# A change to a kernel

A Trainium2 kernel in Tile. Each change is traced through the code before it is run; then its result is given, and at the end why.

## The inputs

From the reference program:

~~~python
D_MODEL = 1024
BATCH = 1
SEQ = 512
DEPTH = 1
MLSTM_HEADS = 4
MLSTM_HEAD_DIM = D_MODEL // 8
MLSTM_WIDTH = MLSTM_HEADS * MLSTM_HEAD_DIM
HGRN_HEADS = 4
HGRN_HEAD_DIM = D_MODEL // 8
HGRN_WIDTH = HGRN_HEADS * HGRN_HEAD_DIM
MIX_WIDTH = MLSTM_WIDTH + HGRN_WIDTH
CONV_WIDTH = 4
MLSTM_CHUNK = 64
HGRN_CHUNK = 16
D_FF = ((8 * D_MODEL // 3 + 255) // 256) * 256
FFN_RESIDUAL_WEIGHT = 0.5
EPS = 1e-6
N_MOD = 9
M_NEG = -1e30
PROJ_SPLITS = [MLSTM_WIDTH, MLSTM_WIDTH, MLSTM_WIDTH, MLSTM_WIDTH, 2 * MLSTM_HEADS,
               HGRN_WIDTH, HGRN_WIDTH, HGRN_WIDTH, HGRN_WIDTH]
PROJ_WIDTH = sum(PROJ_SPLITS)
PROJ_IDX = list(np.cumsum(PROJ_SPLITS)[:-1])
DEPTH_2 = 2
N_MIXERS = 2
D_FF_2 = 4 * D_MODEL
NORM_EPS = 1e-6
GLA_HEADS = 4
GLA_DK = D_MODEL // 2 // GLA_HEADS
GLA_DV = D_MODEL // GLA_HEADS
GLA_GATE_RANK = 16
GLA_TAU = 16.0
GLA_CHUNK = 64
GLA_IN = 2 * GLA_HEADS * GLA_DK + 2 * D_MODEL + GLA_GATE_RANK
DIFF_HEADS = 8
DIFF_DV = 2 * DIFF_DH
Q_BLOCK = 128
def setup_inputs(seed=0):
    out = dict(first_inputs(seed))
    for name, value in second_inputs(seed + 1).items():
        if name != "x":
            out[name + "_2"] = value
    return out
def setup_inputs(seed=0):
    import zlib
    import numpy as np
    out = dict(_drawn_inputs(seed))
    spreads = {}
    factors = {'ffn1_pre_g': 4.922,
     'ffn1_post_g': 6.568,
     'mix_pre_g': 2.886,
     'mix_post_g': 3.35,
     'mlstm_conv_b': 64.0,
     'mlstm_norm_g': 20.392,
     'hgrn_lb_logits': 2.69,
     'hgrn_norm_g': 4.793,
     'ffn2_pre_g': 5.425,
     'ffn2_post_g': 7.495,
     'gla_b_a_2': 4.99,
     'gla_b_r_2': 8.0,
     'gla_norm_g_2': 5.782,
     'diff_lambda_2': 2.817,
     'diff_subln_g_2': 6.263}
    for name, (base, spread) in spreads.items():
        noise = np.random.default_rng([zlib.crc32(name.encode()), seed]).standard_normal(out[name].shape)
        drawn = base * np.exp(spread * noise) if base else spread * noise
        out[name] = __import__('jax').numpy.asarray(drawn.astype(out[name].dtype))
    for name, factor in factors.items():
        out[name] = (out[name] * factor).astype(out[name].dtype)
    return out
~~~

## The kernel

This version passes the check below. Parts that the changes do not touch are left out, as marked.

~~~python
import math
from contextlib import ExitStack
import concourse.bass as bass
import concourse.tile as tile
from concourse import mybir
from concourse._compat import with_exitstack
from concourse.masks import make_identity
F32 = mybir.dt.float32
F32R = mybir.dt.float32r
I32 = mybir.dt.int32
U8 = mybir.dt.uint8
AF = mybir.ActivationFunctionType
ALU = mybir.AluOpType
AX = mybir.AxisListType
T = 512
D = 1024
KD = 8
EPS = 1e-6
NEG = -1e30
FULL = (0, T)
HALVES = ((0, 256), (256, 256))
NW = 7
NRAW = 2
NTMP = 5
@with_exitstack
def kernel_body(ctx: ExitStack, tc: tile.TileContext, a: dict, out: bass.AP, dbg=None):
    nc = tc.nc
    V, S, G, PE = nc.vector, nc.scalar, nc.gpsimd, nc.tensor
    const = ctx.enter_context(tc.tile_pool(name="const", bufs=1))
    wp = ctx.enter_context(tc.tile_pool(name="wp", bufs=NW))
    rawp = ctx.enter_context(tc.tile_pool(name="rawp", bufs=NRAW))
    tp = ctx.enter_context(tc.tile_pool(name="tp", bufs=1))
    pp = ctx.enter_context(tc.tile_pool(name="pp", bufs=1, space=bass.MemoryType.PSUM))
    def ps(tag="pt"):
        return pp.tile([128, 512], F32, tag=tag, name=tag, bufs={"pj": 3, "pt": 2}.get(tag, 1))
    def sl(tag, dt=F32, w=512):
        return tp.tile([128, w], dt, tag=tag, name=tag, bufs=1)
    def tl(dt=F32):
        return tp.tile([128, 512], dt, tag="tmp", name="tmp", bufs=NTMP)
    def sm(w, tag="sm", bufs=6):
        return tp.tile([128, w], F32, tag=tag, name=tag, bufs=bufs)
    def ct(shape, name, dt=F32):
        return const.tile(shape, dt, tag=name, name=name)
    def chained():
        last = []
        def f(ins):
            if last:
                tc.add_manual_dep(ins.ins, last[-1].ins.name,
                                  mybir.DependencyInfo(mybir.DependencyClass.NoSync, mybir.DependencyReason.DATA),
                                  reason="psum accumulation order")
            last.append(ins)
        return f
    def dump(name, ap):
        if dbg and name in dbg:
            nc.sync.dma_start(dbg[name], ap)
    ident = ct([128, 128], "ident")
    make_identity(nc, ident)
    ones = ct([128, 128], "ones")
    V.memset(ones, 1.0)
    inv = {}
    for n in (1024, 256, 128):
        inv[n] = ct([128, 1], f"inv{n}")
        V.memset(inv[n], 1.0 / n)
    mhalf = ct([128, 4], "mhalf")
    V.memset(mhalf, -0.5)
    one_c = ones[:, 0:1]
    cols = {}
    rows = [
        ("c", a["c"], 8),
        ("ada_b1", a["ada_b"][:, 0:2048], 16),
        ("ffn1_pre_g", a["ffn1_pre_g"], 8),
        ("ada_b2", a["ada_b"][:, 2048:9216], 56),
        ("ffn1_post_g", a["ffn1_post_g"], 8),
        ("mix_pre_g", a["mix_pre_g"], 8),
        ("mix_post_g", a["mix_post_g"], 8),
        ("ffn2_pre_g", a["ffn2_pre_g"], 8),
        ("ffn2_post_g", a["ffn2_post_g"], 8),
        None,
        ("conv_w", a["mlstm_conv_w"], 32),
        ("conv_b", a["mlstm_conv_b"], 8),
        ("mnorm_g", a["mlstm_norm_g"], 4),
        ("lb", a["hgrn_lb_logits"], 8),
        ("hnorm_g", a["hgrn_norm_g"], 4),
        ("norm_g_2", a["norm_g_2"], 32),
        ("b_a", a["gla_b_a_2"], 4),
        ("b_r", a["gla_b_r_2"], 8),
        ("gla_g", a["gla_norm_g_2"], 2),
        ("subln_g", a["diff_subln_g_2"], 1),
        ("final_g", a["final_g_2"], 8),
        ("c_2", a["c_2"], 8),
        None,
        ("ada_b_2", a["ada_b_2"], 96),
        None,
    ]
    def flat(ap):
        r = len(ap.shape)
        if r == 1:
            return ap.rearrange("(r p) -> r p", p=128)
        names = "abcd"[: r - 1]
        return ap.rearrange(f"{' '.join(names)} (r p) -> ({' '.join(names)} r) p", p=128)
    stage, r0, pend = None, 0, []
    nst = 0
    for item in rows:
        if item is None:
            pt = ps()
            PE.transpose(pt[:, 0:r0], stage[0:r0, 0:128], ident[0:r0, 0:r0])
            ctile = ct([128, r0], f"cols{nst}")
            V.tensor_copy(ctile, pt[:, 0:r0])
            for n, s, k in pend:
                cols[n] = ctile[:, s:s + k]
            stage, r0, pend = None, 0, []
            nst += 1
            continue
        if stage is None:
            stage = sl(f"xb{nst}")
        n, ap, k = item
        S.dma_start(stage[r0:r0 + k, 0:128], flat(ap))
        pend.append((n, r0, k))
        r0 += k
    h = const.tile([128, KD, T], F32, tag="h", name="h")
    for j in range(4):
        xs = [sl(f"xb{4 + 2 * j}"), sl(f"xb{5 + 2 * j}")]
        for q in range(2):
            nc.sync.dma_start(xs[q], a["x"][0, j * 128:(j + 1) * 128, q * 512:(q + 1) * 512])
            pt = ps()
            for k in range(4):
                PE.transpose(pt[:, k * 128:(k + 1) * 128], xs[q][:, k * 128:(k + 1) * 128], ident)
            S.activation(h[:, q * 4:q * 4 + 4, j * 128:(j + 1) * 128],
                         pt.rearrange("p (k t) -> p k t", t=128), AF.Copy)
    silu_c = ct([128, 8], "silu_c")
    S.activation(silu_c, cols["c"], AF.Silu)
    silu_c2 = ct([128, 8], "silu_c2")
    S.activation(silu_c2, cols["c_2"], AF.Silu)
    mods = {}
    jobs = []
    def ada_steps(w, c0, sc, bias, name):
        st = {}
        def step(half, kk):
            if kk == 0:
                st["acc"] = tp.tile([128, 512], F32, tag="acc", name="acc", bufs=1)
            acc = st["acc"]
            raw = rawp.tile([128, 4, 512], F32, tag="raw", name="raw")
            nc.sync.dma_start(raw, w[kk * 512:(kk + 1) * 512, c0 + half * 512:c0 + half * 512 + 512]
                              .rearrange("(k p) f -> p k f", p=128))
            for k in range(4):
                col = sc[:, kk * 4 + k:kk * 4 + k + 1]
                if kk == 0 and k == 0:
                    V.tensor_scalar(acc, raw[:, 0, :], col, None, op0=ALU.mult)
                else:
                    V.scalar_tensor_tensor(acc, raw[:, k, :], col, acc, op0=ALU.mult, op1=ALU.add)
            if kk == 1:
                if half == 0:
                    st["r"] = ct([128, KD], name)
                p = ps("pj")
                for m in range(4):
                    PE.matmul(p[:, m:m + 1], lhsT=acc[:, m * 128:(m + 1) * 128], rhs=one_c, start=True, stop=True)
                V.tensor_tensor(st["r"][:, half * 4:half * 4 + 4], p[:, 0:4], bias[:, half * 4:half * 4 + 4], op=ALU.add)
                mods[name] = st["r"]
        return [lambda a=a, b=b: step(a, b) for a in range(2) for b in range(2)]
    def ada_now(*args):
        for f in ada_steps(*args):
            f()
        return mods[args[-1]]
    def bg(n=1):
        for _ in range(n):
            if jobs:
                jobs.pop(0)()
    def ada1(j):
        b = cols["ada_b1"][:, j * 8:j * 8 + 8] if j < 2 else cols["ada_b2"][:, (j - 2) * 8:(j - 1) * 8]
        return a["ada_w"][0], j * 1024, silu_c, b, f"mod{j}"
    def ada2(l, j):
        b = cols["ada_b_2"][:, (l * 6 + j) * 8:(l * 6 + j + 1) * 8]
        return a["ada_w_2"][l], j * 1024, silu_c2, b, f"mod{l}_{j}"
    def scale_col(sc, g, name):
        r = ct([128, KD], name)
        V.scalar_tensor_tensor(r, sc, 1.0, g, op0=ALU.add, op1=ALU.mult)
        return r
    def gain_col(g, post, f, name):
        r = ct([128, KD], name)
        V.scalar_tensor_tensor(r, g, f, post, op0=ALU.mult, op1=ALU.mult)
        return r
    def group(w, k0, kn, c0, cn, uc=128):
        raw = rawp.tile([128, kn, cn], F32, tag="raw", name="raw")
        nc.sync.dma_start(raw, w[k0 * 128:(k0 + kn) * 128, c0:c0 + cn].rearrange("(k p) c -> p k c", p=128))
        units = []
        for u in range(cn // uc):
            wt = wp.tile([128, 2, kn, uc], F32R, tag="w", name="w")
            src = raw[:, :, u * uc:(u + 1) * uc]
            S.activation(wt[:, 0], src, AF.Copy)
            V.tensor_tensor(wt[:, 1], src, wt[:, 0].bitcast(F32), op=ALU.subtract)
            units.append(wt)
        return units
    def group_k(w, k0, kn, c0, cn, uk):
        raw = rawp.tile([128, kn, cn], F32, tag="raw", name="raw")
        nc.sync.dma_start(raw, w[k0 * 128:(k0 + kn) * 128, c0:c0 + cn].rearrange("(k p) c -> p k c", p=128))
        units = []
        for u in range(kn // uk):
            wt = wp.tile([128, 2, uk, cn], F32R, tag="w", name="w")
            src = raw[:, u * uk:(u + 1) * uk, :]
            S.activation(wt[:, 0], src, AF.Copy)
            V.tensor_tensor(wt[:, 1], src, wt[:, 0].bitcast(F32), op=ALU.subtract)
            units.append(wt)
        return units
    def fm(p, wt, X, span, c=0):
        s, n = span
        kn = wt.shape[2]
        for k in range(kn):
            xh, xl = X[k]
            wh, wl = wt[:, 0, k, c:c + 128], wt[:, 1, k, c:c + 128]
            PE.matmul(p, lhsT=wh, rhs=xh[:, s:s + n], start=k == 0, stop=False)
            PE.matmul(p, lhsT=wh, rhs=xl[:, s:s + n], start=False, stop=False)
            PE.matmul(p, lhsT=wl, rhs=xh[:, s:s + n], start=False, stop=k == kn - 1)
    def tm(p, wts, X, blk):
        s = blk * 128
        n = 0
        for wt in wts:
            for k in range(wt.shape[2]):
                xh, xl = X[n]
                PE.matmul(p, lhsT=xh[:, s:s + 128], rhs=wt[:, 0, k, :], start=n == 0, stop=False)
                PE.matmul(p, lhsT=xh[:, s:s + 128], rhs=wt[:, 1, k, :], start=False, stop=False)
                PE.matmul(p, lhsT=xl[:, s:s + 128], rhs=wt[:, 0, k, :], start=False, stop=n == KD - 1)
                n += 1
    def pair(bank, i):
        return sl(f"{bank}{2 * i}", F32R), sl(f"{bank}{2 * i + 1}", F32R)
    def split(X, src, span=FULL):
        s, n = span
        S.activation(X[0][:, s:s + n], src, AF.Copy)
        V.tensor_tensor(X[1][:, s:s + n], src, X[0][:, s:s + n].bitcast(F32), op=ALU.subtract)
    def bcast(cols_, nb):
        dg = tl()
        for j in range(nb):
            V.tensor_scalar(dg[:, j * 128:(j + 1) * 128], ident, cols_[:, j:j + 1], None, op0=ALU.mult)
        rb = ps()
        for j in range(nb):
            PE.matmul(rb[:, j * 128:(j + 1) * 128], lhsT=ones, rhs=dg[:, j * 128:(j + 1) * 128], start=True, stop=True)
        return rb
    def tok_mean(src, nb, n):
        pt = ps()
        for j in range(nb):
            PE.matmul(pt[:, j:j + 1], lhsT=src[:, j * 128:(j + 1) * 128], rhs=inv[n], start=True, stop=True)
        return pt
    def rstd(src, nb, n):
        pt = tok_mean(src, nb, n)
        ms = sm(4)
        V.tensor_scalar(ms[:, 0:nb], pt[:, 0:nb], EPS, None, op0=ALU.add)
        r = sm(4)
        G.tensor_tensor(r[:, 0:nb], ms[:, 0:nb], mhalf[:, 0:nb], op=ALU.pow)
        return r
    def rbc(src, nb, n):
        return bcast(rstd(src, nb, n), nb)
    def sq_acc(acc, src, span, first):
        s, n = span
        if first:
            S.activation(acc[:, s:s + n], src, AF.Square)
        else:
            q = tl()
            S.activation(q[:, 0:n], src, AF.Square)
            V.tensor_tensor(acc[:, s:s + n], acc[:, s:s + n], q[:, 0:n], op=ALU.add)
    def modulate(X, A, sh, acc, span):
        s, n = span
        rb = rbc(acc[:, s:s + n], n // 128, 1024)
        for k in range(KD):
            u = tl()
            V.scalar_tensor_tensor(u[:, 0:n], h[:, k, s:s + n], A[:, k:k + 1], rb[:, 0:n], op0=ALU.mult, op1=ALU.mult)
            S.activation(X[k][0][:, s:s + n], u[:, 0:n], AF.Identity, bias=sh[:, k:k + 1])
            V.scalar_tensor_tensor(X[k][1][:, s:s + n], u[:, 0:n], sh[:, k:k + 1], X[k][0][:, s:s + n].bitcast(F32),
                                   op0=ALU.add, op1=ALU.subtract)
    def h_squares(acc, span):
        s, n = span
        for k in range(KD):
            sq_acc(acc, h[:, k, s:s + n], span, k == 0)
    def post_update(y, acc, Gc, span):
        s, n = span
        rb = rbc(acc[:, s:s + n], n // 128, 1024)
        for k in range(KD):
            t = tl()
            V.scalar_tensor_tensor(t[:, 0:n], y[k][:, s:s + n], Gc[:, k:k + 1], rb[:, 0:n], op0=ALU.mult, op1=ALU.mult)
            V.tensor_tensor(h[:, k, s:s + n], h[:, k, s:s + n], t[:, 0:n], op=ALU.add)
    def new_X(bank):
        return [pair(bank, k) for k in range(KD)]
    def ffn(X, w1, w2, wd, F, bank, done, end):
        nf = F // 128
        last = 4
        rest = nf - last
        np_ = -(-rest // 7)
        parts = [rest // np_ + (1 if i < rest % np_ else 0) for i in range(np_)] + [last]
        wgs = {}
        def hidden(f, span, hx):
            s, n = span
            i, c = divmod(f, 2)
            if i not in wgs:
                wgs[i] = (group(w1, 0, KD, i * 256, 256), group(w2, 0, KD, i * 256, 256) if w2 is not None else None)
            g1, g2 = wgs[i]
            p1 = ps("pj")
            fm(p1[:, 0:n], g1[c], X, span)
            t = tl()
            if w2 is not None:
                p2 = ps("pj")
                fm(p2[:, 0:n], g2[c], X, span)
                S.activation(t[:, 0:n], p1[:, 0:n], AF.Silu)
                V.tensor_tensor(t[:, 0:n], t[:, 0:n], p2[:, 0:n], op=ALU.mult)
                S.activation(hx[0][:, s:s + n], t[:, 0:n], AF.Copy)
            else:
                S.activation(t[:, 0:n], p1[:, 0:n], AF.Relu)
                S.activation(hx[0][:, s:s + n], t[:, 0:n], AF.Square)
                V.tensor_tensor(t[:, 0:n], t[:, 0:n], t[:, 0:n], op=ALU.mult)
            V.tensor_tensor(hx[1][:, s:s + n], t[:, 0:n], hx[0][:, s:s + n].bitcast(F32), op=ALU.subtract)
        f0 = 0
        for pi, P in enumerate(parts):
            hx = [pair(bank, (f0 + i) % 8) for i in range(P)]
            nsplit = 0
            if pi == 0:
                nsplit = 2 if w2 is not None else 6
                for span in HALVES:
                    for ff in range(nsplit):
                        hidden(ff, span, hx[ff])
            for ff in range(nsplit, P):
                hidden(f0 + ff, FULL, hx[ff])
                bg(2 if w2 is not None else 1)
            if pi == len(parts) - 1:
                wg = group(wd, f0, P, 0, 512, 256) + group(wd, f0, P, 512, 512, 256)
                for span in HALVES:
                    for m in range(KD):
                        p = ps("pj")
                        fm(p[:, 0:span[1]], wg[m // 2], hx, span, (m % 2) * 128)
                        done(m, p, span, pi == 0, True)
                    end(span)
            else:
                for m in range(KD):
                    if m % 2 == 0:
                        wg = group(wd, f0, P, m * 128, 256)
                    p = ps("pj")
                    fm(p, wg[m % 2], hx, FULL)
                    done(m, p, FULL, pi == 0, False)
            f0 += P
    def post_ffn(Gc, nextX, A, sh):
        y = [sl(f"o{m}") for m in range(KD)]
        acc = sl("ac")
        def done(m, p, span, first, final):
            s, n = span
            if first:
                S.activation(y[m][:, s:s + n], p[:, 0:n], AF.Copy)
            else:
                V.tensor_tensor(y[m][:, s:s + n], y[m][:, s:s + n], p[:, 0:n], op=ALU.add)
            if final:
                sq_acc(acc, y[m][:, s:s + n], span, m == 0)
        def end(span):
            post_update(y, acc, Gc(), span)
            h_squares(acc, span)
            modulate(nextX, A(), sh(), acc, span)
        return done, end
    def res_ffn(gate, nextX, A, sh):
        acc2 = sl("ac")
        def done(m, p, span, first, final):
            s, n = span
            V.scalar_tensor_tensor(h[:, m, s:s + n], p[:, 0:n], gate()[:, m:m + 1], h[:, m, s:s + n],
                                   op0=ALU.mult, op1=ALU.add)
            if final:
                sq_acc(acc2, h[:, m, s:s + n], span, m == 0)
        def end(span):
            if nextX is not None:
                modulate(nextX, A(), sh(), acc2, span)
        return done, end
    def out_proj(X, w, done, end):
        for m in range(KD):
            if m % 2 == 0:
                wg = group(w, 0, KD, m * 128, 256)
            p = ps("pj")
            fm(p, wg[m % 2], X, FULL)
            done(m, p, FULL, True, True)
        for span in HALVES:
            end(span)
    def tm_split(w, X, c0s, sink):
        wts = [group_k(w, 0, KD, c0, 256, 4) for c0 in c0s]
        for hv_ in range(2):
            for u, wt in enumerate(wts):
                for blk in (2 * hv_, 2 * hv_ + 1):
                    p = ps("pj")
                    tm(p[:, 0:256], wt, X, blk)
                    sink(u, blk, p[:, 0:256])
    def tm_full(w, X, c0, sink):
        wt = group_k(w, 0, 4, c0, 512, 2) + group_k(w, 4, 4, c0, 512, 2)
        for blk in range(4):
            p = ps("pj")
            tm(p, wt, X, blk)
            sink(blk, p)
    lazy = {}
    def lz(name, f):
        def g():
            if name not in lazy:
                lazy[name] = f()
            return lazy[name]
        return g
    sh1 = ada_now(*ada1(0))
    A1 = scale_col(ada_now(*ada1(1)), cols["ffn1_pre_g"], "A1")
    for j in range(2, 9):
        jobs += ada_steps(*ada1(j))
    for l in range(2):
        for j in (0, 1, 2, 3, 4, 5):
            jobs += ada_steps(*ada2(l, j))
    X = new_X("xa")
    acc0 = sl("ac")
    for span in HALVES:
        h_squares(acc0, span)
        modulate(X, A1, sh1, acc0, span)
    def mod(name):
        while name not in mods or len(jobs) % 4:
            bg()
        return mods[name]
    G1 = lz("G1", lambda: gain_col(mod("mod2"), cols["ffn1_post_g"], 0.5, "G1"))
    sh2 = lz("sh2", lambda: mod("mod3"))
    A2 = lz("A2", lambda: scale_col(mod("mod4"), cols["mix_pre_g"], "A2"))
    G2 = lz("G2", lambda: gain_col(mod("mod5"), cols["mix_post_g"], 1.0, "G2"))
    sh3 = lz("sh3", lambda: mod("mod6"))
    A3 = lz("A3", lambda: scale_col(mod("mod7"), cols["ffn2_pre_g"], "A3"))
    G3 = lz("G3", lambda: gain_col(mod("mod8"), cols["ffn2_post_g"], 0.5, "G3"))
    ng = cols["norm_g_2"]
    B = {}
    for l in range(2):
        for j, nm in enumerate(("sht", "sct", "gt", "shc", "scc", "gc")):
            B[l, nm] = lz(f"{nm}{l}", lambda l=l, j=j: mod(f"mod{l}_{j}"))
        B[l, "At"] = lz(f"At{l}", lambda l=l: scale_col(B[l, "sct"](), ng[:, l * 16:l * 16 + 8], f"At{l}"))
        B[l, "Ac"] = lz(f"Ac{l}", lambda l=l: scale_col(B[l, "scc"](), ng[:, l * 16 + 8:l * 16 + 16], f"Ac{l}"))
    PHASE(nc, "block 1: feed-forward 1")
    Xm = new_X("xa")
    done, end = post_ffn(G1, Xm, A2, sh2)
    ffn(X, a["ffn1_w_gate"][0], a["ffn1_w_up"][0], a["ffn1_w_down"][0], 2816, "xb", done, end)
    dump("h1", h)
    PHASE(nc, "block 1: mixer")
    rm = ct([128, T], "rm")
    V.memset(rm, 1.0)
    V.memset(rm.rearrange("p (c l) -> p c l", l=128)[:, :, 0:1], 0.0)
    lmask = {}
    for b in (1, 2, 4, 8, 16, 32, 64):
        nb = 64 // b
        m = tl()[:, 0:128].rearrange("p (a e b) -> p a e b", e=2, b=b)
        G.memset(m, 0.0)
        G.memset(m[:, :, 1, :], 1.0)
        G.affine_select(out=m, in_=m, pattern=[[-2 * b, nb], [0, 2], [0, b]], compare_op=ALU.is_ge, fill=0.0,
                        base=0, channel_multiplier=1)
        G.affine_select(out=m, in_=m, pattern=[[2 * b, nb], [0, 2], [0, b]], compare_op=ALU.is_ge, fill=0.0,
                        base=b - 1, channel_multiplier=-1)
        lmask[b] = ct([128, 128], f"lm{b}", U8)
        V.tensor_copy(lmask[b], m.rearrange("p a b c -> p (a b c)"))
    idm = ct([128, 128], "idm", U8)
    V.tensor_copy(idm, ident)
    Abuf = []
    for i in range(2):
        Abuf.append(ct([128, 512], f"A{i}"))
        G.memset(Abuf[i], 0.0)
    cneg = ct([128, 128], "cneg")
    G.memset(cneg, 0.0)
    G.affine_select(out=cneg, in_=cneg, pattern=[[1, 128]], compare_op=ALU.is_ge, fill=NEG, base=0,
                    channel_multiplier=-1)
    lbe = ct([128, 8], "lbe")
    V.tensor_tensor(lbe[:, 0:4], cols["lb"][:, 0:4], cols["lb"][:, 4:8], op=ALU.max)
    lbx = ct([128, 8], "lbx")
    V.tensor_tensor(lbx[:, 0:4], cols["lb"][:, 0:4], lbe[:, 0:4], op=ALU.subtract)
    V.tensor_tensor(lbx[:, 4:8], cols["lb"][:, 4:8], lbe[:, 0:4], op=ALU.subtract)
    S.activation(lbx, lbx, AF.Exp)
    V.tensor_tensor(lbe[:, 4:8], lbx[:, 0:4], lbx[:, 4:8], op=ALU.add)
    V.reciprocal(lbe[:, 4:8], lbe[:, 4:8])
    lb = ct([128, 4], "lbv")
    V.tensor_tensor(lb, lbx[:, 0:4], lbe[:, 4:8], op=ALU.mult)
    oml = ct([128, 4], "oml")
    V.tensor_scalar(oml, lb, -1.0, 1.0, op0=ALU.mult, op1=ALU.add)
    win = a["w_in"][0]
    hv = [sl(f"xb{i}") for i in range(4)]
    mv = [sl(f"xb{i}", w=520) for i in range(4, 8)]
    for blk in range(4):
        mva = mv[blk].rearrange("p (h c) -> p h c", c=130)
        V.memset(mva[:, :, 128:130], 1.0)
    def v_sink(u, blk, p):
        if u < 2:
            S.activation(hv[blk][:, u * 256:(u + 1) * 256], p, AF.Copy)
        else:
            S.activation(mv[blk].rearrange("p (h c) -> p h c", c=130)[:, (u - 2) * 2:(u - 2) * 2 + 2, 0:128],
                         p.rearrange("p (h c) -> p h c", c=128), AF.Copy)
    tm_split(win, Xm, (3080, 3336), v_sink)
    tm_split(win, Xm, (1024, 1280), lambda u, blk, p: v_sink(u + 2, blk, p))
    def proj2(c0, X=None, w=None):
        wt = group(win if w is None else w, 0, KD, c0, 256)
        r = []
        for c in range(2):
            p = ps("pj")
            fm(p, wt[c], Xm if X is None else X, FULL)
            r.append(p)
        return r
    def c4(t):
        return t.rearrange("p (c l) -> p c l", l=128)
    def scan_sum(dst, src):
        V.tensor_tensor_scan(dst, rm, src, 0.0, op0=ALU.mult, op1=ALU.add)
    def transpose4(src):
        pt = ps()
        for c in range(4):
            PE.transpose(pt[:, c * 128:(c + 1) * 128], src[:, c * 128:(c + 1) * 128], ident)
        return pt
    merged = [None] * 8
    def hgrn_head(hd, f, q):
        V.tensor_scalar(f, f, oml[:, hd:hd + 1], lb[:, hd:hd + 1], op0=ALU.mult, op1=ALU.add)
        k = sl("xb12")
        V.tensor_scalar(k, f, -1.0, 1.0, op0=ALU.mult, op1=ALU.add)
        S.activation(f, f, AF.Ln)
        bc = sl("xb13")
        scan_sum(bc, f)
        eb = sl("xb14")
        S.activation(eb, bc, AF.Exp)
        qe = sl("xb15")
        V.tensor_tensor(qe, q, eb, op=ALU.mult)
        ke = tl()
        V.tensor_tensor(c4(ke), c4(bc)[:, :, 127:128].to_broadcast([128, 4, 128]), c4(bc), op=ALU.subtract)
        S.activation(ke, ke, AF.Exp)
        V.tensor_tensor(ke, ke, k, op=ALU.mult)
        pt = transpose4(ke)
        ket = tl()
        S.activation(ket, pt, AF.Copy)
        A = Abuf[hd % 2]
        def put(L, R, mask):
            p = ps()
            for c in range(4):
                PE.matmul(p[:, c * 128:(c + 1) * 128], lhsT=L[:, c * 128:(c + 1) * 128],
                          rhs=R[:, c * 128:(c + 1) * 128], start=True, stop=True)
            V.copy_predicated(c4(A), mask.unsqueeze(1).to_broadcast([128, 4, 128]), c4(p))
        put(k, q, idm)
        for b in (1, 2, 4, 8, 16, 32, 64):
            X_ = tl()
            def v4(t):
                return t.rearrange("p (n e b) -> p n e b", e=2, b=b)
            nb = 256 // b
            mid = v4(bc)[:, :, 0, b - 1:b].to_broadcast([128, nb, b])
            V.tensor_tensor(v4(X_)[:, :, 0, :], mid, v4(bc)[:, :, 0, :], op=ALU.subtract)
            V.tensor_tensor(v4(X_)[:, :, 1, :], v4(bc)[:, :, 1, :], mid, op=ALU.subtract)
            S.activation(X_, X_, AF.Exp)
            V.tensor_tensor(v4(X_)[:, :, 0, :], v4(X_)[:, :, 0, :], v4(k)[:, :, 0, :], op=ALU.mult)
            V.tensor_tensor(v4(X_)[:, :, 1, :], v4(X_)[:, :, 1, :], v4(q)[:, :, 1, :], op=ALU.mult)
            put(X_, X_, lmask[b])
        po = ps("po")
        St = None
        ch = chained()
        for c in range(4):
            cs = slice(c * 128, (c + 1) * 128)
            vc = hv[c][:, hd * 128:(hd + 1) * 128]
            ch(PE.matmul(po[:, cs], lhsT=vc, rhs=A[:, cs], start=True, stop=c == 0))
            if c > 0:
                ch(PE.matmul(po[:, cs], lhsT=St, rhs=qe[:, cs], start=False, stop=True))
            if c < 3:
                pst = ps("pc")
                PE.matmul(pst[:, 0:128], lhsT=ket[:, cs], rhs=vc, start=True, stop=True)
                Sn = sm(256, "st", 2)[:, 0:128]
                if c == 0:
                    V.tensor_copy(Sn, pst[:, 0:128])
                else:
                    V.scalar_tensor_tensor(Sn, St, eb[:, c * 128 + 127:c * 128 + 128], pst[:, 0:128],
                                           op0=ALU.mult, op1=ALU.add)
                St = Sn
        o = sl(f"o{4 + hd}")
        S.activation(o, po, AF.Copy)
        sq = tl()
        S.activation(sq, po, AF.Square)
        rb = rbc(sq, 4, 128)
        V.scalar_tensor_tensor(o, o, cols["hnorm_g"][:, hd:hd + 1], rb, op0=ALU.mult, op1=ALU.mult)
        merged[4 + hd] = o
    for hp in range(2):
        fs, qs = [], []
        for i, p in enumerate(proj2(2568 + hp * 256)):
            f = sl(f"xb{8 + i}")
            S.activation(f, p, AF.Sigmoid)
            fs.append(f)
        for i, p in enumerate(proj2(2056 + hp * 256)):
            q = sl(f"xb{10 + i}")
            S.activation(q, p, AF.Silu)
            qs.append(q)
        for i in range(2):
            hgrn_head(hp * 2 + i, fs[i], qs[i])
    PHASE(nc, 'mlstm')
    gb = ct([128, 2], "gb")
    nc.sync.dma_start(gb[0:4, :], a["mlstm_gate_b"].rearrange("o (t h) -> h (o t)", t=2))
    wt = group(win, 0, KD, 2048, 128)
    pg = ps("pj")
    fm(pg, wt[0], Xm, FULL)
    graw = tl()
    V.tensor_copy(graw[0:8, :], pg[0:8, :])
    pf = ps()
    PE.matmul(pf[0:4, :], lhsT=ident[0:8, 4:8], rhs=graw[0:8, :], start=True, stop=True)
    li = graw
    V.tensor_scalar(li[0:4, :], graw[0:4, :], gb[0:4, 0:1], None, op0=ALU.add)
    lg = ct([128, 512], "rowI")
    S.activation(lg[0:4, :], pf[0:4, :], AF.Abs, bias=gb[0:4, 1:2])
    S.activation(lg[0:4, :], lg[0:4, :], AF.Exp, scale=-1.0)
    S.activation(lg[0:4, :], lg[0:4, :], AF.Ln, bias=1.0)
    lf = ct([128, 512], "rowR")
    V.tensor_scalar(lf[0:4, :], pf[0:4, :], gb[0:4, 1:2], 0.0, op0=ALU.add, op1=ALU.min)
    V.tensor_tensor(lf[0:4, :], lf[0:4, :], lg[0:4, :], op=ALU.subtract)
    bcm = tl()
    V.tensor_tensor_scan(bcm[0:4, :], rm[0:4, :], lf[0:4, :], 0.0, op0=ALU.mult, op1=ALU.add)
    mt = tl()
    V.tensor_tensor_scan(mt[0:4, :], lf[0:4, :], li[0:4, :], NEG, op0=ALU.add, op1=ALU.max)
    R = lf
    V.tensor_tensor(R[0:4, :], bcm[0:4, :], mt[0:4, :], op=ALU.subtract)
    lib = li
    V.tensor_tensor(lib[0:4, :], li[0:4, :], bcm[0:4, :], op=ALU.subtract)
    it = lg
    for c in range(1, 4):
        V.tensor_scalar(it[0:4, c * 128:(c + 1) * 128], R[0:4, c * 128:(c + 1) * 128],
                        mt[0:4, c * 128 - 1:c * 128], None, op0=ALU.add)
    V.memset(it[0:4, 0:128], NEG)
    emt = bcm
# ... lines 608 to 614 left out
    def conv(p, j, tag):
        y = sl(tag)
        cw, cb = cols["conv_w"], cols["conv_b"]
        S.activation(y, p, AF.Identity, scale=cw[:, 24 + j:25 + j], bias=cb[:, j:j + 1])
        for s in (1, 2, 3):
            V.scalar_tensor_tensor(y[:, s:T], p[:, 0:T - s], cw[:, (3 - s) * 8 + j:(3 - s) * 8 + j + 1], y[:, s:T],
                                   op0=ALU.mult, op1=ALU.add)
        S.activation(y, y, AF.Silu)
        return y
    def mlstm_head(hd, q, k):
# ... lines 625 to 627 left out
        W = sl("xb12")
# ... lines 629 to 651 left out
        C = None
        ch, chd = chained(), chained()
        for c in range(4):
# ... lines 655 to 661 left out
            if c < 3:
# ... lines 663 to 665 left out
                if c == 0:
                    V.tensor_copy(Cn, pc[:, 0:130])
                else:
                    V.scalar_tensor_tensor(Cn, C, ab[:, c * 128 + 127:c * 128 + 128], pc[:, 0:130],
                                           op0=ALU.mult, op1=ALU.add)
                C = Cn
# ... lines 672 to 693 left out
    Xo = [None] * 8
    for c0, base, fn in ((3592, 4, AF.Silu), (1536, 0, AF.Sigmoid)):
        for hp in range(2):
            for i, p in enumerate(proj2(c0 + hp * 256)):
                m = base + hp * 2 + i
                t = tl()
# ... lines 700 to 725 left out
    V.memset(wa2, 0.0)
    nc.sync.dma_start(wa2[112:128, :], a["gla_w_a2_2"][0])
    gw = a["gla_w_in_2"][0]
    gv = [[sl(f"xa{2 * i + j}") for j in range(2)] for i in range(4)]
    def g_sink(u, blk, p):
        S.activation(gv[blk][u // 2][:, (u % 2) * 256:(u % 2) * 256 + 256], p, AF.Copy)
    tm_split(gw, X3, (1024, 1280), g_sink)
    tm_split(gw, X3, (1536, 1792), lambda u, blk, p: g_sink(u + 2, blk, p))
    wt = group(gw, 0, KD, 2960, 128)
    pa = ps("pj")
# ... lines 736 to 739 left out
    def e64(t):
        return t.rearrange("p (c e l) -> p c e l", e=2, l=64)
    def gla_head(hd, q, k):
# ... lines 743 to 745 left out
        L = sl("xa12")
# ... lines 747 to 776 left out
        A = Abuf[hd % 2]
# ... lines 778 to 792 left out
        for c in range(4):
# ... lines 794 to 801 left out
            if c < 3:
# ... lines 803 to 805 left out
                if c == 0:
                    V.tensor_copy(Sn, pst[:, 0:256])
                else:
                    V.scalar_tensor_tensor(Sn, St, dec[:, c:c + 1], pst[:, 0:256], op0=ALU.mult, op1=ALU.add)
                St = Sn
# ... lines 811 to 856 left out
    posi = ct([128, 4], "posi", I32)
    nc.sync.dma_start(posi, a["positions_2"].rearrange("o (b p) -> p (o b)", p=128))
    posf = ct([128, 4], "posf")
    V.tensor_copy(posf, posi)
# ... lines 861 to 872 left out
    PI_ = 3.1415925
# ... lines 874 to 881 left out
    lamr = tl()[:, 0:256]
    nc.sync.dma_start(lamr, a["diff_lambda_2"][0].rearrange("a b -> (a b)").partition_broadcast(128))
    lamv = lamr.rearrange("p (a b) -> p a b", b=64)
    V.tensor_tensor(lamv[:, 0, :], lamv[:, 0, :], lamv[:, 1, :], op=ALU.mult)
# ... lines 886 to 900 left out
    def rope(p, blk):
# ... lines 902 to 906 left out
        sb = sinT[:, blk:blk + 1, :].to_broadcast([128, 8, 8])
        w1, w2 = sm(64, "rp", 4), sm(64, "rp", 4)
        w1v = w1.rearrange("p (g d) -> p g d", d=8)
        w2v = w2.rearrange("p (g d) -> p g d", d=8)
        V.tensor_tensor(w1v, pv[:, :, 8:16], sb, op=ALU.mult)
        V.tensor_tensor(w2v, pv[:, :, 0:8], sb, op=ALU.mult)
# ... lines 913 to 917 left out
    def diff_head(hd, qT, kT, vt, hl):
        a1 = ct([128, 512], "A1")
        aT = [ct([128, 512], "A0"), a1[:, 0:384], sm(256, "st", 2), a1[:, 384:512]]
        for i in range(4):
            L = (i + 1) * 128
# ... lines 923 to 937 left out
            V.scalar_tensor_tensor(es[0][:, 0:L], es[0][:, 0:L], mx[:, 6:7], es[1][:, 0:L],
                                   op0=ALU.mult, op1=ALU.subtract)
            pt = ps("pc" if i % 2 else "pd")
            for j in range(i + 1):
                PE.transpose(pt[:, j * 128:(j + 1) * 128], es[0][:, j * 128:(j + 1) * 128], ident)
            for j in range(i + 1):
                dst = aT[j][:, (i - j) * 128:(i - j + 1) * 128]
                if j % 2:
                    S.activation(dst, pt[:, j * 128:(j + 1) * 128], AF.Copy)
                else:
                    V.tensor_copy(dst, pt[:, j * 128:(j + 1) * 128])
        po = ps("po")
# ... lines 950 to 961 left out
        def v_s(blk, p):
            S.activation(vt[blk], p, AF.Copy)
# ... lines 964 to 966 left out
            def r_s(blk, p):
                t = rope(p, blk)
                pt = ps()
                for hl in range(4):
                    PE.transpose(pt[:, hl * 128:(hl + 1) * 128], t[:, hl * 128:(hl + 1) * 128], ident)
                for hl in range(4):
                    S.activation(T2[u][hl][:, blk * 128:(blk + 1) * 128], pt[:, hl * 128:(hl + 1) * 128], AF.Copy)
# ... lines 974 to 991 left out
    dump("h6", h)
    PHASE(nc, "block 2, layer 1: MLP and the last normalisation")
    accf = sl("ac")
    gcf = B[1, "gc"]
    def done(m, p, span, first, final):
        s, n = span
        V.scalar_tensor_tensor(h[:, m, s:s + n], p[:, 0:n], gcf()[:, m:m + 1], h[:, m, s:s + n],
                               op0=ALU.mult, op1=ALU.add)
        if final:
            sq_acc(accf, h[:, m, s:s + n], span, m == 0)
    def end(span):
# ... lines 1003 to 1007 left out
        for j in range(s // 128, (s + n) // 128):
            for q in range(2):
# ... lines 1010 to 1013 left out
                S.activation(t, pt, AF.Copy)
                nc.sync.dma_start(out[0, j * 128:(j + 1) * 128, q * 512:(q + 1) * 512], t)
    ffn(X6, a["mlp_w1_2"][1], None, a["mlp_w2_2"][1], 4096, "xa", done, end)
def _consts():
    import numpy as np
    fr = [float(np.float32(500000.0) ** np.float32(-np.float32(2 * j) / np.float32(16))) for j in range(8)]
    c1 = 6.28125
    r = 2 * math.pi - c1
    c2 = float(np.frombuffer(np.uint32(np.frombuffer(np.float32(r).tobytes(), np.uint32)[0] & 0xFFFFF000).tobytes(),
                             np.float32)[0])
    c3 = float(np.float32(r - c2))
    return fr, (c1, c2, c3)
FREQS, TWO_PI = _consts()
def PHASE(nc, name):
    pass
_INS = [
# ... lines 1030 to 1036 left out
def kernel(**inputs):
    import numpy as _np
    import concourse.bacc as _bacc
    import concourse.tile as _tile
    from concourse import mybir as _mybir
    from concourse.bass_utils import run_bass_kernel_spmd as _run
    nc = _bacc.Bacc("TRN2", target_bir_lowering=False, num_devices=1)
    arrays, args = {}, {}
    for name in _INS:
        v = _np.ascontiguousarray(inputs[name])
        arrays[f"in_{name}_dram"] = v
        args[name] = nc.dram_tensor(f"in_{name}_dram", v.shape, _mybir.dt.from_np(v.dtype), kind="ExternalInput").ap()
    o = nc.dram_tensor("out_0_dram", (1, T, D), F32, kind="ExternalOutput").ap()
# ... lines 1050 to 1054 left out
~~~

## The check

Each version is built for the chip and then run in the instruction-level simulator with its race detector on. The run must end, and the outputs must be finite and agree with the reference within bounds. A version can fail by a data race, a semaphore race, a deadlock, NaN or inf, wrong values, a read of memory that it has not written, or a refusal by the build. The simulator fills memory that was never written with NaN and refuses most reads of bytes that still belong to an earlier tile. Tile gives a tile its slot at its first write; tiles of one tag take their slots in the order in which the code first writes them, while other ready work may be reordered; a deadlock over slots is found when the kernel is built.

## Change 1, to the kernel above

~~~diff
--- before.py
+++ after.py
@@ -19,9 +19,10 @@
 NEG = -1e30
 FULL = (0, T)
 HALVES = ((0, 256), (256, 256))
-NW = 7
+NW = 5
 NRAW = 2
 NTMP = 5
+BG = 11.0
 @with_exitstack
 def kernel_body(ctx: ExitStack, tc: tile.TileContext, a: dict, out: bass.AP, dbg=None):
     nc = tc.nc
@@ -139,16 +140,16 @@
             if kk == 0:
                 st["acc"] = tp.tile([128, 512], F32, tag="acc", name="acc", bufs=1)
             acc = st["acc"]
-            raw = rawp.tile([128, 4, 512], F32, tag="raw", name="raw")
-            nc.sync.dma_start(raw, w[kk * 512:(kk + 1) * 512, c0 + half * 512:c0 + half * 512 + 512]
+            raw = rawp.tile([128, 2, 512], F32, tag="araw", name="araw", bufs=2)
+            nc.sync.dma_start(raw, w[kk * 256:(kk + 1) * 256, c0 + half * 512:c0 + half * 512 + 512]
                               .rearrange("(k p) f -> p k f", p=128))
-            for k in range(4):
-                col = sc[:, kk * 4 + k:kk * 4 + k + 1]
+            for k in range(2):
+                col = sc[:, kk * 2 + k:kk * 2 + k + 1]
                 if kk == 0 and k == 0:
                     V.tensor_scalar(acc, raw[:, 0, :], col, None, op0=ALU.mult)
                 else:
                     V.scalar_tensor_tensor(acc, raw[:, k, :], col, acc, op0=ALU.mult, op1=ALU.add)
-            if kk == 1:
+            if kk == 3:
                 if half == 0:
                     st["r"] = ct([128, KD], name)
                 p = ps("pj")
@@ -156,7 +157,7 @@
                     PE.matmul(p[:, m:m + 1], lhsT=acc[:, m * 128:(m + 1) * 128], rhs=one_c, start=True, stop=True)
                 V.tensor_tensor(st["r"][:, half * 4:half * 4 + 4], p[:, 0:4], bias[:, half * 4:half * 4 + 4], op=ALU.add)
                 mods[name] = st["r"]
-        return [lambda a=a, b=b: step(a, b) for a in range(2) for b in range(2)]
+        return [lambda a=a, b=b: step(a, b) for a in range(2) for b in range(4)]
     def ada_now(*args):
         for f in ada_steps(*args):
             f()
@@ -201,9 +202,16 @@
             V.tensor_tensor(wt[:, 1], src, wt[:, 0].bitcast(F32), op=ALU.subtract)
             units.append(wt)
         return units
+    clk = [0.0, 0.0]
+    def work(us):
+        clk[0] += us
+        while jobs and clk[1] + BG <= clk[0]:
+            clk[1] += BG
+            bg()
     def fm(p, wt, X, span, c=0):
         s, n = span
         kn = wt.shape[2]
+        work(0.65 * kn * n / 512)
         for k in range(kn):
             xh, xl = X[k]
             wh, wl = wt[:, 0, k, c:c + 128], wt[:, 1, k, c:c + 128]
@@ -213,6 +221,7 @@
     def tm(p, wts, X, blk):
         s = blk * 128
         n = 0
+        work(5.2 * wts[0].shape[3] / 512)
         for wt in wts:
             for k in range(wt.shape[2]):
                 xh, xl = X[n]
@@ -316,7 +325,6 @@
                         hidden(ff, span, hx[ff])
             for ff in range(nsplit, P):
                 hidden(f0 + ff, FULL, hx[ff])
-                bg(2 if w2 is not None else 1)
             if pi == len(parts) - 1:
                 wg = group(wd, f0, P, 0, 512, 256) + group(wd, f0, P, 512, 512, 256)
                 for span in HALVES:
@@ -404,7 +412,7 @@
         h_squares(acc0, span)
         modulate(X, A1, sh1, acc0, span)
     def mod(name):
-        while name not in mods or len(jobs) % 4:
+        while name not in mods or len(jobs) % 8:
             bg()
         return mods[name]
     G1 = lz("G1", lambda: gain_col(mod("mod2"), cols["ffn1_post_g"], 0.5, "G1"))
~~~

### Trace

1. Diff in order.
   - `NW` goes from 7 to 5, so tag "w" in `wp` has 5 slots. `BG = 11.0` is new.
   - `ada_steps`: the load becomes [128, 2, 512] under new tag "araw" with 2 slots. Rows are `kk*256`, columns are `kk*2 + k`, the finish is at `kk == 3`, and there are 8 steps per vector instead of 4.
   - New `clk` and `work`, called at the head of `fm` and `tm`; they run ada jobs, which touch "acc", "araw", "pj" and consts.
   - `ffn` loses its `bg(...)` call.
   - `mod` tests `len(jobs) % 8`.

2. Does the new ada indexing cover the contraction once? `w[kk * 256:(kk + 1) * 256` with "(k p) f -> p k f" puts row kk*256 + k*128 + p at partition p, plane k. The scalar is `sc[:, kk * 2 + k:...]`.
   - kk=0 takes rows 0-255 and columns 0, 1. kk=1 takes rows 256-511 and columns 2, 3. kk=3 takes rows 768-1023 and columns 6, 7. All 8 columns of the 1024-long vector are used once.
   - `acc` is initialised at kk=0, k=0 by `tensor_scalar` and is added to afterwards.
   - Operands keep their engines and dtypes: fp32 SBUF data with an fp32 [128,1] pointer scalar. The indexing closes correct.

3. Can `acc` be disturbed between steps? It is one slot of tag "acc", made at kk=0 of each half and kept in `st`. Jobs pop from the front of `jobs` and each vector's 8 steps are contiguous, so the next `acc` is first written only after the four matmuls of kk=3 were issued in code. Tile holds the slot until those readers release it. This closes.

4. Does `mod` still return a finished vector? `mods[name]` is set at kk=3 of half 0, with half 1 still to run. Each vector adds 8 entries, so `len(jobs) % 8` is zero only between vectors, and `while name not in mods or len(jobs) % 8` runs half 1 as well. `ada_now` runs all 8 steps directly for mod0 and mod1. If `work` has stopped inside a vector, the next `mod` call for a name already present finishes that vector. Removing `bg` from `ffn` therefore changes only when jobs run, because every printed user reaches its vector through `lz` and `mod`. Closed.

5. Can a job inserted by `work` break a PSUM group or its slots? `work` stands before the first matmul of `fm` and of `tm`, so no accumulation group of that call is open.
   - In `hidden` with `w2`, p1 is written. The job inside the second `fm` then first-writes its own "pj" tile, and p2 comes after it. That is three live tiles at most for 3 slots, and the job's tile is drained by `V.tensor_tensor(st["r"]...)` with no need of p2.
   - If `work` runs two steps in one call, at most one of any 4 consecutive steps takes a bank.
   - In `proj2`, p of c=0 may be live, then the job's tile, then p of c=1: also three.
   - The job's bank is its own 2 KiB tile. The four `start=True` single-column matmuls accumulate nothing across one another, so the bank-wide clear of written bits, which the Trainium skill's PSUM page describes, loses nothing here. Closed.

6. Does "araw" fit? Each tile is 2*512*4 = 4096 bytes, so 2 slots add 8 KiB. The "w" tiles are at most 2*8*128*4 = 8192 bytes, and two slots fewer saves 16 KiB. SBUF use falls. Closed.

7. Do 5 "w" slots hold what each user keeps live at once?
   - `out_proj`, `proj2`, and the middle parts of `ffn`: 2 units per group.
   - `tm_split`: 2 groups of `8/4` = 2 units, 4 live across both `hv_` passes.
   - `tm_full`: 2 + 2 = 4 live.
   - Last `ffn` part: `group(wd, f0, P, 0, 512, 256)` gives 2 units and the second call 2, so 4 live over both halves.
   - First part with `w2`: `nsplit = 2`, only i=0, 2 + 2 = 4 live over both halves. All of these fit in 5.

8. The first part without `w2` remains: `nsplit = 2 if w2 is not None else 6`. The last printed call is `ffn(X6, a["mlp_w1_2"][1], None, ..., 4096, ...)`. Here nf = 32, rest = 28, np_ = 4, parts = 7, 7, 7, 7, 4, so P = 7 and all six split columns exist. By hand, with span (0,256):
   - ff=0 gives i=0, so `group(w1, 0, KD, 0, 256)` writes units w0, w1.
   - ff=1 uses w1.
   - ff=2 gives i=1, writing w2, w3. ff=3 uses w3.
   - ff=4 gives i=2, whose group writes w4, then w5.
   Then span (256,256) runs ff=0..5 again with the cached `wgs`, so w0 is read once more by `hidden(0, ...)` in the second half. Six units are live together where the passing code had 7 slots.

9. Could w0's slot free before w5 needs it? w5 is the sixth tile, and its first write (`S.activation(wt[:, 0], src, AF.Copy)`) needs one of w0..w4 released. Each of w0..w3 is last read by the second-half call of its own column, and w4 by second-half `hidden(4)`. The earliest possible release is w0's, after second-half `hidden(0)`. An earlier ffn's "w" tiles holding slots would only make matters worse.

10. Could reordering run second-half `hidden(0)` early, ahead of w5? Its output tile is `p1 = ps("pj")`, and tiles of one tag are first written in code order. First-half `hidden(5)` takes its "pj" tile before second-half `hidden(0)` does, and that tile's first write is a matmul with `lhsT=wh` from w5. So the cycle is: w5's first write waits for w0's release; w0's release waits for the second-half `hidden(0)` matmuls; these write a "pj" tile that must follow `hidden(5)`'s; and that one waits for w5. The "tmp" tile `t = tl()` adds the same order. Nothing in the cycle is timing dependent.

11. Could the inserted jobs or the omitted lines break the cycle? `work` only adds tiles; none of its operations releases a "w" tile. Lines of `diff_head` and `end` are left out and lie outside these six columns. The last `ffn` call itself is printed in full, so the cycle does not rest on an unseen line.

12. Weighing: the ada rewrite, `mod`, `work` and the space all close. The `NW = 5` change meets six simultaneously live "w" units in the MLP's first part, a circular wait over slots on every schedule. Slot deadlocks are found when the kernel is built, so that comes before any simulated value. The forecast is a deadlock.

Verdict before the run: it deadlocks (chance of passing: 4 in 100).

### Result

The version deadlocked.

~~~text
DeadlockException: Deadlock detected!
Tile raw_11564 (needed by I-11565, InstDMACopy from kernel.py::185) is waiting for a slot of tag 'raw' (without tag= or offset=, a tile's tag is its name) of pool 'rawp' (bufs=2); all of that tag's slots are held by raw_11270, raw_11526.
Tile w_11275 (needed by I-11276, InstActivation from kernel.py::190) is waiting for a slot of tag 'w' (without tag= or offset=, a tile's tag is its name) of pool 'wp' (bufs=5); all of that tag's slots are held by w_11131, w_11134, w_11199, w_11202, w_11272.
Tile acc_11605 (needed by I-11608, InstTensorScalarPtr from kernel.py::149) is waiting for a slot of tag 'acc' (without tag= or offset=, a tile's tag is its name) of pool 'tp' (bufs=1); all of that tag's slots are held by acc_11206.
Tile araw_11614 (needed by I-11615, InstDMACopy from kernel.py::144) is waiting for a slot of tag 'araw' (without tag= or offset=, a tile's tag is its name) of pool 'rawp' (bufs=2); all of that tag's slots are held by araw_11606, araw_11610.
If the tiles on a line above must be live at the same time, raise bufs= for their tag or give some of them another tag.
  line 1058, in kernel: with _tile.TileContext(nc) as tc:
~~~

## Trying a fix

Step 8 found it, and steps 9 and 10 closed the cycle: w_11131, w_11134, w_11199, w_11202 and w_11272 fill 5 slots, and w_11275 is the sixth unit. Four split columns need only four units, so `nsplit` can shrink while `NW = 5` stays.

~~~diff
--- before.py
+++ after.py
@@ -320,5 +320,5 @@
             nsplit = 0
             if pi == 0:
-                nsplit = 2 if w2 is not None else 6
+                nsplit = 2 if w2 is not None else 4
                 for span in HALVES:
                     for ff in range(nsplit):
~~~

Both half passes now cover columns 0 to 3, hence four "w" units; columns 4 to 6 run once over `FULL`, and their units take slots released in order. The waits for "raw", "acc" and "araw" should clear with it. No tile grows and each sum is unchanged. The remaining risk is a left-out user with more live units, or a "pj" or "acc" order newly made by `work` later on; neither shows in the printed lines. Chance of passing: 88 in 100.

The patched version passed the check.

The run confirms that four split columns fit in five slots. It does not show which MLP call stopped the build, and the patched version was not run on a chip. The patch cures the fault and keeps `NW = 5`. It gives up the early first-half pass of columns 4 and 5, which now run once over `FULL`. `NW = 6` would be the other place, at the price of one more slot.

## Why change 1 failed

The rule is Tile's: a slot frees only after its tile's last access, for these units their last reader, and tiles of one tag are first written in code order. Units cached in `wgs` for the second half of `HALVES` therefore need a slot each through the first half, until their last reader in the second half. Before the change, `NW = 7` protected these lines.

On a chip. The build stops while the instructions are being ordered, so no program exists and nothing reaches a chip.

The trace in hindsight. The forecast was right, and steps 8 to 10 decided it. Step 4 is false in "every printed user reaches its vector through `lz` and `mod`": `sh1` and `A1` take theirs from `ada_now`, as the same step says earlier; the closing holds all the same. Step 8 ties the fault to the last printed call; the message does not name the call, and the layer 0 MLP call is in left-out lines. The deadlock shows nothing on the ada indexing or the values. The patched version keeps those lines and passed.

To carry over. When a change lowers the slot count of a weight pool, count the units that each loop keeps cached for a second pass over the same columns, in every branch of the split count, and check that the first pass can write them all.
